# A change to a kernel

A Trainium2 kernel in raw Bass. Each change is traced through the code before it is run; then its result is given, and at the end why.

## The inputs

From the reference program:

~~~python
D_MODEL = 1024
BATCH = 1
SEQ = 512
DEPTH = 2
N_MEM = 256
N_MIXERS = 2
N_A = (DEPTH + 1) // 2
N_B = DEPTH // 2
MIX_WIDTH = D_MODEL
MEM_HEADS = 4
MEM_HEAD_DIM = MIX_WIDTH // 4 // MEM_HEADS
MEM_WIDTH = MEM_HEADS * MEM_HEAD_DIM
MIXER_WIDTH = MIX_WIDTH - MEM_WIDTH
GLA_HEADS = 4
GLA_DV = MIXER_WIDTH // GLA_HEADS
GLA_DK = GLA_DV // 2
GLA_HK = GLA_HEADS * GLA_DK
GLA_GATE_RANK = 16
GLA_GATE_TAU = 16.0
GLA_CHUNK = 64
GLA_IN = 2 * GLA_HK + MIXER_WIDTH + GLA_GATE_RANK + MEM_WIDTH + MIX_WIDTH
DIL_GROUPS = ((128, 1), (512, 4), (2048, 16))
DIL_HEADS = 6
DIL_HEAD_DIM = MIXER_WIDTH // DIL_HEADS
DIL_IN = len(DIL_GROUPS) * 3 * MIXER_WIDTH + MEM_WIDTH + MIX_WIDTH
ROPE_THETA = 500000.0
ROPE_DIM = DIL_HEAD_DIM // 4
NORM_EPS = 1e-6
CTX_LEN = 256
GRID_W = 64
HG_WIDTH = D_MODEL // 2
HG_DIM = 128
HG_HEADS = HG_WIDTH // HG_DIM
CHUNK = 64
DA_WIDTH = D_MODEL // 4
DA_HEADS = 4
DA_V = DA_WIDTH // DA_HEADS
DA_QK = DA_V // 2
Q_BLOCK = 128
FT_GROUPS = 4
def setup_inputs(seed=0):
    out = dict(first_inputs(seed))
    for name, value in second_inputs(seed + 1).items():
        if name != "x":
            out[name + "_2"] = value
    return out
def setup_inputs(seed=0):
    import zlib
    import numpy as np
    out = dict(_drawn_inputs(seed))
    spreads = {}
    factors = {'mem_norm_w': 8.0,
     'norm_w': 2.813,
     'b_gate': 2.694,
     'gla_norm_w': 5.505,
     'norm_g_2': 3.02,
     'hg_lb_logits_2': 8.0,
     'hg_onorm_2': 8.0,
     'da_subln_2': 8.0}
    for name, (base, spread) in spreads.items():
        noise = np.random.default_rng([zlib.crc32(name.encode()), seed]).standard_normal(out[name].shape)
        drawn = base * np.exp(spread * noise) if base else spread * noise
        out[name] = __import__('jax').numpy.asarray(drawn.astype(out[name].dtype))
    for name, factor in factors.items():
        out[name] = (out[name] * factor).astype(out[name].dtype)
    return out
~~~

## The kernel

This version passes the check below. Parts that the changes do not touch are left out, as marked.

~~~python
import math
import itertools
from collections import Counter
from contextlib import ExitStack
import numpy as np
import concourse.bass as bass
from concourse import mybir
F32 = mybir.dt.float32
F32R = mybir.dt.float32r
BF16 = mybir.dt.bfloat16
U16 = mybir.dt.uint16
U32 = mybir.dt.uint32
# ... lines 13 to 28 left out
CBASE = CW["dil"][0]
VROWS = [("mem_norm", 8), ("norm", 16), ("norm_g", 64), ("hg_onorm", 2), ("hg_lb", 16), ("c", 8), ("c_ctx", 8)]
VO = {}
_o = 0
for _n, _w in VROWS:
    VO[_n] = _o
    _o += _w
VTOT = _o
# ... lines 37 to 98 left out
    def add(self, kind, *key):
        self.count[kind] += 1
        self.steps.append((kind, self.count[kind], key))
        return self.count[kind]
# ... lines 103 to 120 left out
    def wait_ge(self, name, value):
        if self.met.get(name, 0) < value:
            self.met[name] = value
            self.o.wait_ge(self.sems(name), value)
# ... lines 125 to 179 left out
class Norm:
    def __init__(self, src, outs, col, g, b, need):
        self.src, self.outs, self.col, self.g, self.b, self.need = src, outs, col, g, b, need
        self.split, self.adds, self.los, self.tmps, self.n = len(outs) == 2, 0, 0, [], 0
        self.banks, self.until, self.hn, self.lo_col = (0, 1, 2, 3), (), None, col
class Head:
    def __init__(self, K, V, nt, q, dirs, v, outs, bufs, pair, turn, out):
        self.K, self.V, self.nt, self.q, self.dirs, self.v, self.outs, self.b = K, V, nt, q, dirs, v, outs, bufs
        self.pair, self.turn, self.out, self.need, self.vneed = pair, turn, out, [], []
        self.state, self.q_ready, self.steps, self.lv, self.am, self.slots = {}, {}, [], {}, {}, {}
        self.cum, self.kt, self.dec, self.begun, self.multiplied, self.ended, self.gneed = {}, {}, {}, False, False, False, None
def build(nc, A, out, dump=None):
    with ExitStack() as ctx:
        made = {}
        def sem(name):
            if name not in made:
                made[name] = ctx.enter_context(nc.semaphore("s_" + name))
            return made[name]
        PS = ctx.enter_context(nc.psum_tensor("PS", [128, 8, 512], F32))[:, :, :]
        top = [-(-nc.sbuf_base // 32) * 32]
        def at(name, offset, cols, dt=F32):
            return nc.alloc_sbuf_tensor_at(name, [128, cols], dt, offset=offset)[:, :]
        def sb(name, cols):
            top[0] += 4 * cols
            return at(name, top[0] - 4 * cols, cols)
        CON = sb("CON", CBASE)
# ... lines 206 to 215 left out
        HT = sb("HT", 8 * 768)
# ... lines 217 to 221 left out
        EX = sb("EX", 4096)
# ... lines 223 to 226 left out
        class Arena:
            def __init__(self, base=AR, size=ARN, at=0):
                self.at, self.base, self.size = at, base, size
            def get(self, cols):
                assert self.at + cols <= self.size, (self.at, cols, self.size)
                self.at += cols
                return self.base[:, self.at - cols:self.at]
        def con(name):
            lo, hi = CW[name]
            return CON[:, lo:hi]
# ... lines 237 to 239 left out
        HT3 = HT.rearrange("p (k n) -> p k n", k=8)
        G3 = EX.rearrange("p (i n) -> p i n", i=4)
        MX = EX[:, 0:2048].rearrange("p (i n) -> p i n", i=2)
        hk = lambda k: HT3[:, k, :]
        xt = lambda i: X3[:, i, :] if i < 4 else XC3[:, i - 4, :]
# ... lines 245 to 250 left out
        def vec(name, at_=0, n=8):
            return VEC[:, VO[name] + at_:VO[name] + at_ + n]
        def modcol(l, j, who):
            return MOD[:, 96 * l:96 * l + 96].rearrange("p (j k c) -> p j k c", j=6, k=8)[:, j, :, who]
        def gcol(l, j):
            return vec("norm_g", 32 * l + 8 * j)
# ... lines 257 to 261 left out
        bank = lambda b: PS[:, b, :]
        def banks(*ids):
            return Ring(*[bank(b) for b in ids])
        def pair(b):
            return PS[:, b:b + 2, :]
        P = Plan()
# ... lines 268 to 279 left out
        def fence():
            return P.add("fence")
        def load(src, kt, n, slot=None):
# ... lines 283 to 285 left out
            src = src if isinstance(src, list) else [(0, n, src)]
            v = wslots[slot][:, 0:kt * n].rearrange("p (k n) -> p k n", k=kt)
            loads = [(v[:, :, lo:lo + w], a if kt == 0 else a.rearrange("(k p) n -> p k n", p=128)) for lo, w, a in src]
# ... lines 289 to 292 left out
        def load_flat(ap, cols):
# ... lines 294 to 296 left out
            c = Chunk(slot, wslots[slot][:, 0:cols], (f"w{slot}", wloads[slot]), wuntil[slot], [(wslots[slot][:, 0:cols], ap)])
            P.add("load", c)
            return c
        def proj(out_, pairs, chunk, need, until, copies, free=(), beside=None, hold=False):
# ... lines 301 to 304 left out
            P.add("pj1", p)
            p.n = P.count["pj1"]
# ... lines 307 to 315 left out
        def proj_copies(p):
            P.add("pjc", p)
# ... lines 318 to 338 left out
        def norm_begin(v):
            v.n = P.add("norm1", v)
            v.hn = v.hn or hn_bufs
        def norm_end(v):
            assert P.add("norm2", v) == v.n
# ... lines 344 to 351 left out
        def norms(items):
            norm_begin(items[0])
            for i, v in enumerate(items):
                if i + 1 < len(items):
                    norm_begin(items[i + 1])
                done = norm_end(v)
            return done
        def dump_now(name, ap):
            if dump is not None:
                fence()
                P.add("dump", dump(name, ap), ap, P.count["fence"])
        VR, BR_, GR, LAMR, SC = (EX[:, 2048 + lo:2048 + hi] for lo, hi in ((0, 128), (128, 256), (256, 512), (512, 768), (768, 1024)))
        P.add("begin")
# ... lines 365 to 376 left out
        def mem_job(m, PB, PT, sring, tring, oring):
# ... lines 378 to 385 left out
            n = P.add("ma_x", m)
# ... lines 387 to 455 left out
        def project_out(BRv, nb, tiles, gain, extra, W, copies, finish, parts, same, need=None, r=None, between=None, free=()):
            def turned(i):
                points = []
                for a in range(0, nb, 4):
# ... lines 460 to 464 left out
                    cols = slice(128 * i, 128 * i + 128)
                    if i == tiles[0]:
                        t.eng = eng_of(a // 4 + i)
                        t.copies = [(HT3[:, k, cols], t.bk[:, 128 * (k - a):128 * (k - a) + 128], gain(k)) for k in range(a, b)]
                    else:
                        t.eng = "p"
                        per = b - a if same else 1
                        t.copies = [(parts.high[:, k:k + per, cols], parts.low[:, k:k + per, cols],
# ... lines 473 to 475 left out
                    P.add("turn", t)
                    eng = "a" if t.eng == "a" else "d"
                    turn_counts[eng] += 1
                    t.done = ("turn_" + eng, turn_counts[eng])
# ... lines 480 to 482 left out
            src = lambda k: HT3[:, k, :] if k < nb else extra[:, k - nb, :]
            def products(i, c):
                cols = slice(128 * i, 128 * i + 128)
                pairs = []
                for k in range(8):
                    if i == tiles[0] or k >= nb:
                        pairs.append((src(k)[:, cols], W[c].view[:, k, :]))
                    else:
                        h, l, wh, wl = parts.high[:, k, cols], parts.low[:, k, cols], parts.hi[c][k], parts.lo[c][:, k, :]
# ... lines 492 to 496 left out
            for i in tiles:
                points, got = got, turned(i + 1) if i + 1 in tiles else None
                ps, bs = [], []
                for c, w in enumerate(W):
                    b = 4 + (2 * i + c) % 4
                    steps = proj(bank(b), products(i, c), w, [*points, parts.ready[c]] if i != tiles[0] else points,
                                 out_until.get(b, ()), copies(i, c, bank(b)), free)
# ... lines 504 to 525 left out
        def gates_applied(BRv, G):
            ns = [P.add("ga", BRv[:, i, :], G[:, i, :]) for i in range(4)]
            return {i: ("ga_d", n) for i, n in enumerate(ns)}
        def modulation(l, halves, b, slots, width=512, more=lambda: None, started=False):
            if not started:
                P.add("mod_0", bank(b))
# ... lines 532 to 539 left out
            for c0 in range(0, count, 4):
                for q in range(4):
                    w = chunks[c0 + q]
                    n = P.add("mod_m", w, bank(b)[:, 128 * q:128 * q + 128], P.count["mod_0"], P.count["mod_d"], width)
# ... lines 544 to 550 left out
                P.add("mod_h", halves, bank(b), n)
                yield
                P.add("mod_t", halves, bank(b))
# ... lines 554 to 556 left out
                P.add("mod_d", l, c0, bank(b), width)
# ... lines 558 to 568 left out
        gbufs = [dict(E=ar.get(512), KT=ar.get(384), SP=ar.get(8 * 192), A=ar.get(256)) for _ in range(2)]
# ... lines 570 to 586 left out
        class SplitPiece:
# ... lines 588 to 600 left out
                    m = P.add("cvh", self.his[j], self.chunk.view[:, ks, :], self.chunk.ready, self.until)
                    m = P.add("cvl", self.his[j], self.lo[:, ks, :], self.chunk.view[:, ks, :], m)
                    self.ready = Chunk(self.chunk.slot, None, ("cv_d", m), (), ())
                del self.left[:groups]
            def used(self):
                split_until[self.p % 2] = (("pj", P.count["pj1"]),)
        split_until, splits = [(), ()], []
        def ahead(groups):
            if splits[-1:] and splits[-1].left:
                splits[-1].convert(groups)
        def next_split():
            if len(splits) < 13 and taken[0] < len(fetched):
                splits.append(SplitPiece(len(splits), fetched[taken[0]]))
        def split_piece():
            w = splits[-1]
            w.convert(4)
# ... lines 617 to 637 stand in the diff
        ths.append(norm_end(items[1]))
        fring = banks(5, 6)
        known = {}
        def steps_of(out_, pairs, w, need, dst, eng, scale=None, free=(), halves=True):
            j, bk, until = fring.take()
            o = out_(bk)
            for p in proj(o, pairs, w, need, until, [(eng, dst, o, scale)], free):
                if halves:
                    yield
            fring.done(j, *p.done)
            got.append(p.done[0])
            if not halves:
                yield
        got = []
        def since(n):
            return list({name: (name, max(v for m, v in got[n:] if m == name)) for name, _ in got[n:]}.values())
# ... lines 654 to 666 left out
        def next_norm():
            if len(ths) < 6:
                if len(ths) < 5:
                    norm_begin(items[len(ths) + 1])
                ths.append(norm_end(items[len(ths)]))
# ... lines 672 to 691 left out
        def low_gates():
            for h in range(4):
# ... lines 694 to 696 left out
                n = P.add("gl", h, bk[0:96, :], until, low_ready)
# ... lines 698 to 706 left out
        def projections():
            yield from memkv(0, ths[1], next_norm)
            next_norm()
            P.add("setup2")
            yield from memkv(1, ths[1], begin_split)
            split_until[1] = (("pj", P.count["pj1"]),)
# ... lines 713 to 737 left out
            P.add("ld", "x0", X3, A["x"].rearrange("o (i p) n -> p (o i) n", p=128), 0, (("pj", P.count["pj1"]),))
# ... lines 739 to 806 left out
        fence()
        P.add("ld", "mem", XC3, A["ctx_2"].rearrange("o (i p) n -> p (o i) n", p=128), P.count["fence"], ())
# ... lines 809 to 877 left out
        parts_load(0, (("fence", 4 * P.count["fence"]),))
        def then_normed(i, ps, bs):
            v = Norm(X3[:, i, :], DH, 128 * i, vec("norm", 8), None, [*ps[0].done, *ps[1].done, gated[3]])
            v.banks, v.hn, v.tmps = (2, 3), HN2, TMP2
            ths.append(v)
            norm_begin(v)
# ... lines 884 to 895 left out
        def rec_bufs(K, V, nt, nd, mask, early, late, products, weights, decays):
            TT = 128 * nt
            def own(get):
                return dict(SP=[Ring(get(nt * V)) for _ in range(nd)], QH=[Ring(get(TT)) for _ in range(nd)], DEC=[Ring(decays.pop()) for _ in range(nd)])
            both = dict(KH=Ring(early(TT)), KT=[Ring(early(K * nt)) for _ in range(nd)], mask_need=mask)
# ... lines 901 to 904 left out
            return [dict(both, **first), dict(both, **second)]
        def prepare(H, before=None):
# ... lines 907 to 909 left out
            for d, (k, lg, rev, order) in enumerate(H.dirs):
# ... lines 911 to 918 left out
                H.state[d] = dict(sp=sp[0:K, 0:nt * V].rearrange("p (i n) -> p i n", n=V), until=sp_until, at={})
                H.slots[d] = (jt, js, jq, jd)
                n = P.add("hp1", H, d, kh[0:K, 0:H.nt * 128], kh_until, dec, dec_until, qh[0:K, 0:nt * 128], qh_until)
# ... lines 922 to 928 left out
                for a in range(0, nt, 4):
                    e = min(nt, a + 4)
                    while H.turn.full():
                        yield
                    j, bk, until = H.turn.take()
                    m = P.add("hp3", H, d, a, e, kh, kt, bk, until, kt_until, ("hp_m", n))
                    H.turn.done(j, ("hp_v", m))
# ... lines 936 to 954 left out
            for g0 in range(0, len(H.steps), per):
                some = H.steps[g0:g0 + per]
                while H.turn.full():
                    yield
                j, bk, until = H.turn.take()
# ... lines 960 to 970 left out
                H.turn.done(j, ("hp_u", m))
# ... lines 972 to 988 left out
        def levels_begin(H, u):
# ... lines 990 to 993 left out
            H.lv[u] = dict(j=j, xb=xb, exped=("hl_e", n))
# ... lines 995 to 1059 left out
        def scale_cols(cols, l, j, gc):
            for who in range(2):
                n = P.add("cols", cols[who], modcol(l, j, who), gc)
            return cols, ("cols", n)
# ... lines 1064 to 1066 left out
        CL = pieces_of(MISC[:, 80:128], 8, 8, 16, 16)
        spilled = [16]
        P.add("ld", "spill", XSP[:, 0:4096], X, P.count["fence"], (("norm_s", P.count["norm2"]),))
        P.add("ld", "tables", DM, A["k_const"][:, CW["dil"][0]:CW["dil"][1]], P.count["fence"], ())
        normed = [("norm_m", 2 * P.count["norm2"])]
# ... lines 1072 to 1187 left out
                    j, tb, until = tring.take()
                    eng = eng_of(lo // 4)
                    turn_counts["t" + eng] += 1
                    m = P.add("da_t", a, n, lo, hi, tb, until, eng)
                    tring.done(j, ("da_c" + eng, turn_counts["t" + eng]))
                    groups.append(tring.until[j][0])
                SB.done(js, ("da_t", m))
                yield
                a.v = []
                for gg in range(3):
                    a.v += [V_[:, i + 1 - a.ns[gg] + j, 128 * gg:128 * gg + 128] for j in range(a.ns[gg])]
                j, ob, until = oring.take()
                m = P.add("da_o", a, n, groups, ob, until, BR2[:, i, 128 * h:128 * h + 128])
                oring.done(j, ("da_f", m))
                PTb.done(jt, ("da_o", m))
            qk_until[h % 2] = (("da_o", m),)
# ... lines 1204 to 1210 stand in the diff
        qm_done = memory_queries()
        thc = [norm_end(v) for v in ctx_norms]
        qk_until[1] = (("norm_t", 2 * P.count["norm2"]), *ths[3])
        sall_until[0] = (("norm_m", 2 * P.count["norm2"]),)
        mems = itertools.chain(*mem_jobs(1, QM2, BR2, PB2, PT2, tring, tring, tring, qm_done))
        for h in range(6):
            if h < 5:
                for _ in with_some(rounds([head_attend(h), head_project(h + 1)]), mems, 0.62):
                    pass
            else:
                for _ in with_some(head_attend(h), mems, 1):
                    next(gates, None)
        for _ in itertools.chain(mems, gates):
            pass
        last = (("pj", P.count["pj1"]),)
        wuntil.update({0: last, 1: last})
        W = out_weights(A["w_out"][1])
        P.add("ld", "spill", X, XSP[:, 0:4096], P.count["fence"], last)
        spilled[0] += 16
        fence()
        FW = AR[:, 0:1024]
        P.add("ld", "tables", FW, A["final_norm_w"].rearrange("(o n) -> o n", o=1).broadcast_to([128, 1024]), P.count["fence"], ())
# ... lines 1233 to 1235 left out
        def final_normed(i, ps, bs):
            n = P.add("fnorm", i, [*ps[0].done, *ps[1].done, gated[3]], EX[:, 0:1024])
            v = Norm(X3[:, i, :], [HDs[0], LTs[0]], 128 * i, cols[0], modcol(0, 0, 0), [cneed, ("fn_x", n)])
            v.banks, v.tmps = (2, 3), [AR[:, 25088 + 512 * c:25600 + 512 * c] for c in range(2)]
            ths.append(v)
            norm_begin(v)
# ... lines 1242 to 1251 left out
        projected = (("pj", P.count["pj1"]),)
        high_until = projected
        def residual_rows(GV, cl, dgs, l, j, gc, ring):
            for who in range(2):
                n = P.add("rr_c", cl[:, 8 * who:8 * who + 8], modcol(l, j, who), gc)
                for half in range(2):
                    m = P.add("rg", cl[:, 8 * who + 4 * half:8 * who + 4 * half + 4], dgs[half], n)
                yield
                for half in range(2):
                    j_, bk, until = ring.take()
                    eng = eng_of(half)
                    P.add("rr", GV[:, who, 512 * half:512 * half + 512], dgs[half], m - 1 + half, bk, until, eng)
                    rr_counts[eng] += 1
                    ring.done(j_, ("rr_" + eng, rr_counts[eng]))
            yield
        rr_counts = Counter()
        def add_normed(y, i, GV, need, junk):
            return "an_x", P.add("an", y, xt(i), GV[:, 0 if i < 4 else 1, :], need, junk)
        arp = con("arope").rearrange("p (c i a n) -> p c i a n", c=2, i=4, a=2)
# ... lines 1271 to 1277 stand in the diff
                if a.h == 3:
                    P.add("df_q", a, SQ)
            jobs = []
            for i in tiles:
                for h in range(4):
                    a = Att()
                    a.i, a.h, a.l = i, h, l
                    a.spans, a.k0, a.nk = ([(0, 512), (512, 768)], 0, 6) if i < 4 else ([(512, 768)], 4, 2)
                    n = len(jobs)
                    a.p, a.t = PAs[n % 2], PTds[n % 2]
                    a.maps = [a.p[:, 0:a.nk // 2, 256 * m:256 * m + 256] for m in range(2)]
                    f, o = h // 2, (h % 2) * 64
                    a.q = [QKT[o + 32 * m:o + 32 * m + 32, f, 128 * i:128 * i + 128] for m in range(2)]
                    a.k = [QKT[o + 32 * m:o + 32 * m + 32, 2 + f, :] for m in range(2)]
                    a.v = [DV[:, a.k0 + j, 64 * h:64 * h + 64] for j in range(a.nk)]
                    a.o, a.rows = BR[:, i, 512 + 64 * h:576 + 64 * h], BR[:, i, 512:768]
# ... lines 1294 to 1310 left out
        for l in range(2):
# ... lines 1312 to 1345 left out
            for at_, i in enumerate(order):
# ... lines 1347 to 1363 left out
                if both and at_ == 1:
                    for ks in (slice(0, 4), slice(4, 8)):
                        n = P.add("cvh", LXs[0][:, ks, :], HT3[:, ks, 512:768], ths[5][-1], ())
                        ctx_n = P.add("cvl", LXs[0][:, ks, :], HDs[0][:, ks, 512:768], HT3[:, ks, 512:768], n, (("pj", p.n),))
                if at_ in (3, 4):
                    W2.until = (("norm_t", 2 * P.count["norm2"]),)
# ... lines 1370 to 1378 left out
            n, need = P.count["fence"], (("norm_s", P.count["norm2"]),)
# ... lines 1380 to 1390 left out
            need = (("pj", P.count["pj1"]),)
            fence()
            for ks in (slice(0, 4), slice(4, 8)):
                for lo, other in ((0, LTs[l][:, ks, 0:256]), (256, LTs[l][:, ks, 256:512]), (512, LXs[l][:, ks, :])):
                    n = P.add("rj", HT3[:, ks, lo:lo + 256], HDs[l][:, ks, lo:lo + 256].bitcast(F32), other.bitcast(F32), need)
# ... lines 1396 to 1417 left out
            fence()
            n, ar.at = P.count["fence"], base
# ... lines 1420 to 1428 left out
            def late(cols, late_arenas=late_arenas):
                return [a for a in late_arenas if a.at + cols <= a.size][0].get(cols)
# ... lines 1431 to 1573 left out
            fence()
            for d in range(2):
                P.add("ld", "mask", hb[0]["mask"][d].bitcast(U16), A["k_mask"][:, 512 * d:512 * d + 512], P.count["fence"], ())
# ... lines 1577 to 1603 left out
            fence()
            n = P.count["fence"]
# ... lines 1606 to 1610 left out
            xneed = [("spill", spilled[0])]
# ... lines 1612 to 1621 left out
            GV, GF = (EX[:, 2048 * j:2048 * j + 2048].rearrange("p (c n) -> p c n", c=2) for j in range(2))
            tr = banks(0, 1)
            cols, cneed = scale_cols(CL[0:2], l, 4, gc(2))
            ON = vec("hg_onorm", l, 1)
            items = []
# ... lines 1627 to 1642 left out
            def convert(kind, b, c):
# ... lines 1644 to 1646 left out
                src = w.view[:, 2 * c - k0:2 * c - k0 + 2, :] if kind == "up" else w.view[:, :, 512 * c:512 * c + 512]
                j, wc, until = wcr.take()
                o = wc.rearrange("p (s k n) -> p s k n", s=2, k=2)
                n = P.add("cvh", o[:, 0], src, w.ready, until)
                n = P.add("cvl", o[:, 0], o[:, 1], src, n)
# ... lines 1652 to 1658 left out
            rows = itertools.chain(residual_rows(GV, CL[2], DGs, l, 2, gc(1), tr), residual_rows(GF, CL[3], DGs, l, 5, gc(3), tr))
            first_tile = 0
            def between(i, c, items=items, rows=rows):
                next(rows, None)
                if i and c:
                    norm_end(items[-1])
            def after_y(i, ps, bs, GV=GV, rows=rows, xneed=xneed, SQs=SQs, TMs=TMs, items=items, hn=hn, tmps=tmps, HH=HH, cols=cols, cneed=cneed, l=l):
                if i != first_tile:
                    next(rows, None)
# ... lines 1668 to 1675 left out
                n = P.add("rs", [bank(b) for b in bs], [p.n for p in ps], SQs, TMs, xt(i), GV[:, 0 if i < 4 else 1, :], [*gneed, *xneed])
                for b in bs:
                    out_until[b] = (("rs_t", 2 * n),)
                v = Norm(xt(i), HH, 128 * i, cols[i // 4], modcol(l, 3, i // 4), [cneed, ("rs_x", n)])
# ... lines 1680 to 1682 left out
                items.append(v)
                norm_begin(v)
            project_out(BR, 6, range(nt), lambda k, ON=ON, l=l: ON if k < 4 else SUBC[:, l:l + 1], FTT, W, lambda i, c, bk: [], after_y,
                        OutParts(f"OC{l}", W, 6, [WC_AT + 4 * 512 * j for j in range(12)], *HH), True, r=tr, between=between)
            for _ in rows:
# ... lines 1688 to 1695 left out
            ufree = {b_: [*tr.until[b_], *(("norm_m", 2 * items[-2].n),)] if b_ < 2 else [("norm_m", 2 * items[-2].n)] if b_ < 4 else list(out_until[b_]) for b_ in range(6)}
            for b_, j in zip((6, 7) if both else (4, 5, 6, 7), range(4)):
                drn.until[j] = (*out_until[b_], ("norm_m", 2 * items[-1].n)) if b_ > 5 else out_until[b_]
# ... lines 1699 to 1742 left out
            early_tiles = [("norm_h", items[3 if both else 2].los), ("norm_l", items[3 if both else 2].los)]
            cut = 512 if both else 384
            opening = [conv.pop(x) for x in work[:2]]
            for c, (j, o, ready) in enumerate(opening):
                up(c, o, [ready], [span_of(0, early_tiles, 0, cut)])
                if c == 0:
                    th = norm_end(items[-1])
# ... lines 1750 to 1754 left out
            for kind, b, c in sched[2:]:
# ... lines 1756 to 1776 left out
                elif c == 0:
# ... lines 1778 to 1781 left out
                    cols, cneed = scale_cols(CL[0:2], 1, 1, gcol(1, 0))
                    ths = [None] * 6
                    def ending(halves=halves, b=b, ja=ja, ac=ac, an=an, done={}, nu=tuple(x for b_ in (2, 3) for x in ufree[b_]), both=both, nt=nt, down=down,
                               Yf=Yf, GF=GF, fneed=fneed, yat=yat, JUNK=JUNK, hn1=hn1, cols=cols, cneed=cneed, ths=ths):
                        for i in range(nt + 3):
# ... lines 1787 to 1793 left out
                            if both and 2 <= i <= nt + 1:
                                v = Norm(xt(i - 2), [HDs[1], (LTs if i < 6 else LXs)[1]], 128 * (i - 2), cols[(i - 2) // 4], modcol(1, 0, (i - 2) // 4), [cneed, done[i - 2]])
                                v.lo_col, v.tmps = 128 * ((i - 2) % 4), [AR[:, 21504 + 512 * c:22016 + 512 * c] for c in range(2)]
                                v.banks, v.until, v.hn = (2, 3), nu, hn1
                                norm_begin(v)
# ... lines 1799 to 1811 left out
                    if not both:
                        for _ in follow:
                            pass
                    if both:
                        order, tring_until = list(range(6)), [tuple(ufree[4]), tuple(ufree[5])]
                        lring_until = [tuple(ufree[0]), tuple(ufree[1]), drn.until[0], drn.until[1]]
            dump_now(f"z{l}", X)
        P.add("stored")
        def pe_program(e):
            mm = lambda o, l, r, start, stop: e.o.matmul(o, l, r, start=start, stop=stop, skip_group_check=True)
            def turn(bk, ins):
                for i, a in enumerate(ins):
                    m = e.o.transpose(bk[0:a.shape[1], 128 * i:128 * i + a.shape[0]], a, ident[0:a.shape[0], 0:a.shape[0]])
                return m
            def group(o, pairs):
                for i, (l, r) in enumerate(pairs):
# ... lines 1828 to 1835 stand in the diff
            def norm2(n, v):
                for hf in range(2):
                    u = 2 * n - 1 + hf
                    e.wait_ge("norm_s", n)
                    e.wait_all(v.until)
                    e.wait_ge("norm_m", u - len(v.banks))
                    hn = v.hn[n % 2]
                    turn(bank(v.banks[(u - 1) % len(v.banks)]), [hn[:, 128 * (4 * hf + k):128 * (4 * hf + k + 1)] for k in range(4)]).then_inc(sem("norm_t"))
            def pj0(n, p):
                e.wait_all(p.need)
                e.wait_all(p.until)
                half = len(p.pairs) // 2
                for k in range(half):
                    mm(p.out, *p.pairs[k], k == 0, False)
            def pj1(n, p):
                half = len(p.pairs) // 2
# ... lines 1852 to 1859 left out
            def ma_t(n, m):
                e.wait_ge("ma_e", n)
                e.wait_all(m.tb_until)
                turn(m.tb, [m.p[:, 128 * j:128 * j + 128] for j in range(2)]).then_inc(sem("ma_t"))
# ... lines 1864 to 1867 left out
            def turn_(n, t):
                e.wait_all(t.need)
                e.wait_all(t.until)
                turn(t.bk, t.ins).then_inc(sem("turn_p"))
# ... lines 1872 to 1882 left out
            def mod_t(n, halves, t):
                e.wait_ge("mod_h", n)
                turn(t, [h[:, lo:lo + 128] for h in halves for lo in range(0, h.shape[1], 128)]).then_inc(sem("mod_t"))
            def gl(n, h, bk, until, ready):
# ... lines 1887 to 1890 left out
            def hp3(n, H, d, a, b, kh, kt, bk, until, kt_until, ready):
                e.wait_ge(*ready)
                e.wait_all(until)
                turn(bk, [kh[0:H.K, 128 * i:128 * i + 128] for i in range(a, b)]).then_inc(sem("hp_t"))
# ... lines 1895 to 1939 left out
            def g3(n, g, bk, until):
                e.wait_ge("g_o", n)
                e.wait_all(until)
                turn(bk, [g.lg[:, 128 * i:128 * i + 128] for i in range(4)]).then_inc(sem("g_t"))
# ... lines 1944 to 1952 left out
            def g5(n, g, to, until, u):
# ... lines 1954 to 1956 left out
                for c, o in to.items():
# ... lines 1958 to 1974 left out
            def qturn(n, ins, tb, until, ready, to, eng, free):
                e.wait_ge(*ready)
                e.wait_all(until)
                turn(tb, ins).then_inc(sem("qturn_p"))
# ... lines 1979 to 1984 left out
            def da_t(n, a, x, lo, hi, tb, until, eng):
                e.wait_ge("da_e", x)
                e.wait_all(until)
                turn(tb, [a.p[:, 128 * j:128 * j + 128] for j in range(lo, hi)]).then_inc(sem("da_t"))
# ... lines 1989 to 1996 left out
            def df_s(n, a):
                e.wait_ge("df_e", 2 * (n - 1))
                for lo, hi in a.spans:
                    b = 0 if lo == a.spans[0][0] else 1
                    for m_ in range(2):
                        m = e.o.matmul(bank(2 * m_ + b)[:, 0:hi - lo], a.q[m_], a.k[m_][:, lo:hi], start=True, stop=True)
                m.then_inc(sem("df_s"))
            def df_t(n, a):
# ... lines 2005 to 2007 left out
                for lo in range(0, a.nk, 4):
                    m = turn(bank(4 + lo // 4), [a.maps[0][:, j // 2, 128 * (j % 2):128 * (j % 2) + 128] for j in range(lo, min(a.nk, lo + 4))])
                m.then_inc(sem("df_t"))
            def df_o(n, a):
                e.wait_ge("df_c", n)
                group(bank(5)[:, 256:320], [(a.t[:, 128 * j:128 * j + 128], a.v[j]) for j in range(a.nk)]).then_inc(sem("df_o"))
# ... lines 2014 to 2026 left out
            def dn(n, o, ac, tk, bk, need, y, first, before):
                e.wait_all(need)
                for kk in range(2):
                    ah, al = ac[:, 0, kk, tk], ac[:, 1, kk, tk]
                    mm(bk, ah, o[:, 0, kk, :], kk == 0, False)
                    mm(bk, ah, o[:, 1, kk, :], False, False)
                    m = mm(bk, al, o[:, 0, kk, :], False, kk == 1)
                m.then_inc(sem("dn"))
            return dict(setup=setup, fence=fence, norm2=norm2, pj0=pj0, pj1=pj1, ma_s=ma_s, ma_t=ma_t, ma_o=ma_o, turn=turn_, mod_m=mod_m, mod_t=mod_t,
                        gl=gl, hp3=hp3, hp4=hp4, hl3=hl3, ho=ho, g3=g3, g4=g4, g5=g5, g6=g6, qturn=qturn, da_s=da_s, da_t=da_t, da_o=da_o, rr=rr, df_s=df_s,
                        df_t=df_t, df_o=df_o, up=up, dn=dn, dump=dumped(e))
        def act_program(e):
            def rstd(st, n, count, name, v):
                e.wait_ge(name, v)
                e.activation(st[:, n:2 * n], st[:, 0:n], ACT.Ln, scale=1.0 / count, bias=eps).then_inc(sem(name))
                e.wait_ge(name, v + 1)
# ... lines 2043 to 2050 stand in the diff
                    e.activation(CV[:, :, i], vec(name), ACT.Silu).then_inc(sem("cond"))
                for l in range(2):
                    e.wait_ge("set_d", LAM_AT[l])
                    e.activation(SC[:, 66:68], SC[:, 64:66], ACT.Exp).then_inc(sem("set_a"))
                e.wait_ge("set_d", LB_AT)
                e.activation(lbw[1], lbw[1], ACT.Exp).then_inc(sem("set_a"))
                e.activation(lbw[2], lbw[2], ACT.Exp).then_inc(sem("set_a"))
            def fence(n):
                e.o.drain().then_inc(sem("fence"))
                e.wait_ge("fence", 4 * n)
            def norm1(n, v):
                st = stat(0, 4, n)
                e.wait_all(v.need)
                e.wait_ge("norm_t", 2 * (n - 2))
                e.wait_ge("norm_s", n - 4)
                e.activation(v.hn[n % 2], v.src, ACT.Square, accum_out=st[:, 0:1]).then_inc(sem("norm_a"))
                rstd(st, 1, D, "norm_a", 3 * n - 2)
            def norm2(n, v):
# ... lines 2069 to 2077 left out
            def pj1(n, p):
                if not p.hold:
                    pjc(n, p)
            def pjc(n, p):
# ... lines 2082 to 2086 left out
            def ma_x(n, m):
# ... lines 2088 to 2091 left out
            def mod_h(n, halves, bk, m):
# ... lines 2093 to 2098 left out
                a.then_inc(sem("mod_h"))
            def ga(n, b, g):
                e.activation(g, g, ACT.Silu).then_inc(sem("ga_a"))
            def turn_(n, t):
# ... lines 2103 to 2112 left out
            def gl(n, h, bk, until, ready):
# ... lines 2114 to 2121 left out
            def hp1(n, H, d, kh, kh_until, dec, dec_until, qh, qh_until):
# ... lines 2123 to 2132 left out
            def hp3(n, H, d, a, b, kh, kt, bk, until, kt_until, ready):
# ... lines 2134 to 2217 left out
            def df_t(n, a):
                e.wait_ge("df_t", n)
                e.wait_ge("df_o", n - 2)
                for lo in range(0, a.nk, 4):
                    hi = min(a.nk, lo + 4)
                    m = e.activation(a.t[:, 128 * lo:128 * hi], bank(4 + lo // 4)[:, 0:128 * (hi - lo)], ACT.Copy)
# ... lines 2224 to 2236 left out
                e.activation(lg, lg, ACT.Ln).then_inc(sem("hl"))
            def hv(n, g, ready):
                e.wait_ge(*ready)
                e.activation(g, g, ACT.Silu).then_inc(sem("hv"))
            def cvh(n, hi, src, ready, until):
                e.wait_ge(*ready)
                e.wait_all(until)
                e.activation(hi, src, ACT.Copy).then_inc(sem("cv_a"))
            def gt(n, v, pg, pu, up_n, until, late, a_until):
                e.wait_ge("up", up_n)
                e.wait_all(until)
                e.activation(v, pg, ACT.Silu).then_inc(sem("gt_s"))
                if late:
                    gt_end(n, late, a_until)
            def gt_end(n, late, a_until):
                hi, lo, v, m, _ = late
# ... lines 2253 to 2266 stand in the diff
                copy(MISC[:, 4:9], bk[:, 384:389]).then_inc(sem("set_d"))
                e.wait_ge("set_d", 4)
            def setup2(n):
                for l in range(2):
                    ts(MISC[:, 7 + l:8 + l], MISC[:, 7 + l:8 + l], 1.0 - LIN[l], None, ALU.mult).then_inc(sem("set_d"))
                e.wait_ge("more", 16 * len(MORE_LOADS))
                for l in range(2):
                    a4 = LAMR[:, 128 * l:128 * l + 128].rearrange("p (a n) -> p a n", a=4)
                    s2 = SC[:, 0:64].rearrange("p (a n) -> p a n", a=2)
                    v = 6 + 4 * l
                    e.wait_ge("set_d", v)
                    tt(s2, a4[:, 0:4:2, :], a4[:, 1:4:2, :], ALU.mult).then_inc(sem("set_d"))
                    e.wait_ge("set_d", v + 1)
                    e.o.tensor_reduce(SC[:, 64:66], s2, AX, ALU.add).then_inc(sem("set_d"))
                    e.wait_ge("set_a", l + 1)
                    tt(SC[:, 68:69], SC[:, 66:67], SC[:, 67:68], ALU.subtract).then_inc(sem("set_d"))
                    e.wait_ge("set_d", v + 3)
                    ts(LB[:, l:l + 1], SC[:, 68:69], LIN[l], None, ALU.add).then_inc(sem("set_d"))
                L3 = vec("hg_lb", 0, 16).rearrange("p (d l a) -> p d l a", d=2, l=2)
# ... lines 2286 to 2304 left out
            def fence(n):
                e.o.drain().then_inc(sem("fence"))
                e.wait_ge("fence", 4 * n)
            def norm1(n, v):
                hn, st = v.hn[n % 2], stat(0, 4, n)
                e.wait_ge("norm_a", 3 * n)
                ts(hn, v.src, st[:, 1:2], None, ALU.mult).then_inc(sem("norm_s"))
            def norm2(n, v):
                for hf in range(2):
# ... lines 2314 to 2321 left out
                    tt(to, k3(bank(v.banks[(u - 1) % len(v.banks)])), gb, ALU.mult).then_inc(sem("norm_m"))
# ... lines 2323 to 2332 left out
            def pj1(n, p):
                if not p.hold:
                    pjc(n, p)
            def pjc(n, p):
# ... lines 2337 to 2347 left out
            def ma_x(n, m):
# ... lines 2349 to 2366 left out
            def ga(n, b, g):
                e.wait_ge("ga_a", n)
                tt(b, b, g, ALU.mult).then_inc(sem("ga_d"))
            def turn_(n, t):
# ... lines 2371 to 2398 left out
            def gl(n, h, bk, until, ready):
# ... lines 2400 to 2406 left out
            def hp1(n, H, d, kh, kh_until, dec, dec_until, qh, qh_until):
# ... lines 2408 to 2468 left out
                tt(M.rearrange("p (t n) -> p t n", t=2), L["S"], mk, ALU.mult).then_inc(sem("hl_z"))
# ... lines 2470 to 2504 left out
            def g5(n, g, to, until, u):
# ... lines 2506 to 2509 left out
                for c, r in to.items():
# ... lines 2511 to 2588 left out
            def cols(n, to, m, g):
                stt(to, m, 1.0, g, ALU.add, ALU.mult).then_inc(sem("cols"))
# ... lines 2591 to 2625 left out
            def df_o(n, a):
                e.wait_ge("df_o", n)
                copy(a.o, bank(5)[:, 256:320]).then_inc(sem("df_y"))
            def df_q(n, a, sq):
                st = stat(44, 8, n)
                e.wait_ge("df_y", 4 * n)
                tt(sq, a.rows, a.rows, ALU.mult).then_inc(sem("df_q"))
                e.wait_ge("df_q", 4 * n - 3)
                e.o.tensor_reduce(st[:, 0:4], sq.rearrange("p (h n) -> p h n", h=4), AX, ALU.add).then_inc(sem("df_q"))
            def df_f(n, a):
                e.wait_ge("df_q", 4 * n)
                v = a.rows.rearrange("p (h n) -> p h n", h=4)
# ... lines 2638 to 2648 left out
            def cvl(n, hi, lo, src, high, need=()):
                e.wait_ge("cv_a", high)
                e.wait_all(need)
                tt(lo, src, hi.bitcast(F32), ALU.subtract).then_inc(sem("cv_d"))
# ... lines 2653 to 2668 left out
            return dict(setup=setup, setup2=setup2, fence=fence, norm1=norm1, norm2=norm2, pj1=pj1, pjc=pjc, ma_x=ma_x, ma_t=ma_t, ma_f=ma_f, ga=ga, turn=turn_, mod_0=mod_0, mod_d=mod_d,
                        gl=gl, hp1=hp1, hp2=hp2, hp5=hp5, hl1=hl1, hl2=hl2, hl4=hl4, hoe=hoe, gz=gz, g1=g1, g2=g2, g4=g4, g5=g5, g7=g7, rope_d=rope_d, rope_a=rope_a, qturn=qturn,
                        da_x=da_x, da_t=da_t, da_o=da_o, fnorm=fnorm, rr_c=rr_c, rg=rg, rr=rr, cols=cols, an=an, rs=rs, df_x=df_x, df_w=df_w, df_o=df_o, df_q=df_q,
                        df_f=df_f, qzero=qzero, hg2=hg2, cvl=cvl, gt=gt, gt_end=gt_end, dn=dn, dump=dumped(e))
        def pool_program(e):
            tt = e.o.tensor_tensor
            def fence(n):
                e.o.drain().then_inc(sem("fence"))
                e.wait_ge("fence", 4 * n)
# ... lines 2678 to 2701 left out
                e.wait_ge(*L["exped"])
                for l in range(7):
                    v = lambda a: a.rearrange("p (n t h) -> p n t h", t=2, h=64 >> l)[:, :, 1 if rev else 0, :]
                    m = tt(v(x3[:, l, :]), v(x3[:, l, :]), v(k[:, 128 * i:128 * i + 256]), ALU.mult)
                m.then_inc(sem("hl_g"))
            def g2(n, g):
                e.wait_ge("g_e", n)
                e.wait_all(g.need)
                tt(g.q, g.q, g.E, ALU.mult).then_inc(sem("g_q"))
            def an(n, y, x, gv, need, junk):
                e.wait_ge("an_y", n)
                tt(x, x, y, ALU.add).then_inc(sem("an_x"))
            def rj(n, o, a, b, need):
                e.wait_all(need)
                tt(o, a, b, ALU.add).then_inc(sem("rj"))
            return dict(fence=fence, rj=rj, hp2=hp2, hl1=hl1, hl2=hl2, g2=g2, an=an, dump=dumped(e))
# ... lines 2718 to 2727 stand in the diff
                    e.o.dma_start(X3[:, 2 * i:2 * i + 2, :], A["x"][:, 256 * i:256 * i + 256, :].rearrange("o (i p) n -> p (o i) n", p=128)).then_inc(sem(f"x{i}"), 16)
                for to, src in MORE_LOADS:
                    e.o.dma_start(to, src).then_inc(sem("more"), 16)
            def load(n, c):
                e.wait_all(c.until)
                for to, src in c.loads:
                    e.o.dma_start(to, src).then_inc(sem(c.ready[0]), 16)
            def ld(n, name, to, src, fences, need):
                e.wait_ge("fence", 4 * fences)
                e.wait_all(need)
                e.o.dma_start(to, src).then_inc(sem(name), 16)
            def dump_(n, to, src, fences):
                e.wait_ge("fence", 4 * fences)
                e.o.dma_start(to, src).then_inc(sem("dump"), 16)
            def store(n, i, done):
                e.wait_ge(*done)
                e.o.dma_start(out[0, 128 * i:128 * i + 128, :], X3[:, i, :]).then_inc(sem("out"), 16)
            def stored(n):
                e.wait_ge("out", 64)
                e.wait_ge("dump", 16 * P.count["dump"])
            return dict(begin=begin, setup=setup, inputs=inputs, load=load, ld=ld, dump=dump_, store=store, stored=stored)
        def dumped(e):
            def wait(n, to, src, fences):
                e.wait_ge("dump", 16 * n)
            return wait
        rows = {"mem_norm": A["mem_norm_w"].rearrange("(a n) -> a n", n=128),
                "norm": A["norm_w"].rearrange("l (a n) -> (l a) n", n=128),
                "norm_g": A["norm_g_2"].rearrange("l g (a n) -> (l g a) n", n=128),
                "hg_onorm": A["hg_onorm_2"],
                "hg_lb": A["hg_lb_logits_2"].rearrange("d l (a n) -> (d l a) n", n=128),
# ... lines 2758 to 2765 stand in the diff
                        (GR[1:2, 192:256], gw[:, 0:64]), (GR[2:3, 128:256], gw[:, 64:192])]
        CONST_LOADS += [(GR[3:5, 128 + 64 * h_:192 + 64 * h_], sub) for h_ in range(2)]
        MORE_LOADS = [(CON[:, 136:CBASE], A["k_const"][:, 136:CBASE])]
        MORE_LOADS += [(LAMR[:, 128 * l:128 * l + 128],
                         A["da_lambda_2"][l:l + 1].rearrange("o a n -> o (a n)").broadcast_to([128, 128])) for l in range(2)]
        CONST_N = 16 * len(CONST_LOADS)
        lbw = [SC[:, 128 + 8 * i:136 + 8 * i].rearrange("p (d a) -> p d a", d=2) for i in range(6)]
        LAM_AT, LB_AT = (8, 12), 17
        DEC_N = {(id(k_[0]), k_[1]): n_ for kind, n_, k_ in P.steps if kind == "hp1"}
        for engine, wrap, program in ((nc.tensor, Queue, pe_program), (nc.scalar, ActQueue, act_program),
                                      (nc.vector, Queue, dve_program), (nc.gpsimd, Queue, pool_program), (nc.sync, Queue, sp_program)):
            handlers = program(wrap(engine, sem))
            for kind, n, key in P.steps:
                if kind in handlers:
                    handlers[kind](n, *key)
_INS = ["x", "mem", "mem_norm_w", "norm_w", "w_memkv", "w_out", "w_in_a", "w_gate_up", "b_gate", "gla_norm_w",
        "w_in_b", "final_norm_w", "c_2", "ctx_2", "c_ctx_2", "w_mod_2", "b_mod_2", "norm_g_2", "w_in_2", "w_out_2",
        "hg_lb_logits_2", "hg_onorm_2", "da_lambda_2", "da_subln_2", "w_ffn_in_2", "w_ffn_out_2"]
def kernel(**inputs):
# ... lines 2785 to 2789 left out
    arrays, A = {}, {}
    for name in _INS:
        a = _np.ascontiguousarray(inputs[name])
        arrays[f"in_{name}"] = a
        A[name] = nc.dram_tensor(f"in_{name}", a.shape, _mybir.dt.from_np(a.dtype), kind="ExternalInput").ap()
    for name, a in zip(("k_const", "k_dft", "k_dftc", "k_mask", "k_gla"), shape_tables()):
        arrays[name] = a
        A[name] = nc.dram_tensor(name, a.shape, _mybir.dt.from_np(a.dtype), kind="ExternalInput").ap()
# ... lines 2798 to 2801 left out
~~~

## The check

Each version is built for the chip and then run in the instruction-level simulator with its race detector on. The run must end, and the outputs must be finite and agree with the reference within bounds. A version can fail by a data race, a semaphore race, a deadlock, NaN or inf, wrong values, a read of memory that it has not written, or a refusal by the build. The simulator fills memory that was never written with NaN and refuses most reads of bytes that still belong to an earlier tile.

## Change 1, to the kernel above

~~~diff
--- before.py
+++ after.py
@@ -617,21 +617,21 @@
             piece()
             next_split()
             return w
+        items = [Norm(MX[:, i, :], [HT3], 512 + 128 * i, vec("mem_norm"), None, [("mem", 32)]) for i in range(2)]
+        for v in items:
+            norm_begin(v)
+        P.add("setup")
         fetch()
         fetch()
-        P.add("setup")
         P.add("inputs")
         P.add("ld", "tables", WGU[0:16, :], A["w_gate_up"].rearrange("o a n -> (o a) n"), 0, ())
         P.add("ld", "tables", R64, A["k_gla"][:, 0:512].bitcast(F32), 0, ())
         P.add("ld", "tables", CAUSAL, A["k_gla"][:, 512:576], 0, ())
         mods = modulation(0, MODH, 7, [1] * 12, started=True)
         P.add("mod_0", bank(7))
-        items = [Norm(MX[:, i, :], [HT3], 512 + 128 * i, vec("mem_norm"), None, [("mem", 16)]) for i in range(2)]
         items += [Norm(X3[:, i, :], [HA, LA[:, i]], 128 * i, vec("norm"), None, [(f"x{i // 2}", 16)]) for i in range(4)]
         for v in items[2:]:
             v.lo_col, v.tmps = 0, [gbufs[0]["SP"][:, 512 * c:512 * c + 512] for c in range(2)]
-        for v in items[:2]:
-            norm_begin(v)
         P.add("gz", [b["A"] for b in gbufs])
         ths = [norm_end(items[0])]
         norm_begin(items[2])
@@ -1204,7 +1204,7 @@
         gates = gate_job(lring)
         interleave([head_project(0)], 1)
         cols, cneed = scale_cols(CL[0:2], 0, 1, gcol(0, 0))
-        ctx_norms = [Norm(xt(i), [HT3], 128 * i, cols[1], modcol(0, 0, 1), [cneed, ("mem", 32)]) for i in (4, 5)]
+        ctx_norms = [Norm(xt(i), [HT3], 128 * i, cols[1], modcol(0, 0, 1), [cneed, ("mem", 48)]) for i in (4, 5)]
         for v in ctx_norms:
             v.banks, v.until, v.hn = (1, 2), sall_until[0], HN2
             norm_begin(v)
@@ -1271,7 +1271,7 @@
         cs64 = con("cs64")
         RATE, FILL, MODS = ((1, 2, 2, 1), (1.4, 2.5, 2.5, 1)), ((0.45, 0.69), (0, 0.92)), (1.4, 1.4, 2.2, 2.6)
         FLOW = 0.64, 0.93
-        xneed = [("mem", 32)]
+        xneed = [("mem", 48)]
         def attention_stage(l, tiles, QKT, DV, BR, PAs, PTds, SQ, fill):
             def product(a):
                 P.add("df_o", a)
@@ -1828,8 +1828,9 @@
                     m = mm(o, l, r, i == 0, i == len(pairs) - 1)
                 return m
             def setup(n):
+                e.wait_ge("mem", 32)
                 e.wait_ge("const", CONST_N)
-                turn(bank(0), [VR[0:VTOT, :], BR_[0:96, :], GR[0:4, 0:96], GR[0:5, 128:256]]).then_inc(sem("set_pe"))
+                turn(bank(7), [VR[0:VTOT, :], BR_[0:96, :], GR[0:4, 0:96], GR[0:5, 128:256]]).then_inc(sem("set_pe"))
             def fence(n):
                 e.o.drain().then_inc(sem("fence"))
                 e.wait_ge("fence", 4 * n)
@@ -2043,8 +2044,6 @@
                 e.activation(st[:, n:2 * n], st[:, n:2 * n], ACT.Exp, scale=-0.5).then_inc(sem(name))
             def begin(n):
                 e.preload(ACT.Ln)
-            def setup(n):
-                e.wait_ge("const", CONST_N)
             def setup2(n):
                 for i, name in enumerate(("c", "c_ctx")):
                     e.wait_ge("set_d", 1)
@@ -2253,14 +2252,14 @@
                 e.wait_ge("gt_m", m)
                 e.wait_all(a_until)
                 e.activation(hi, v, ACT.Copy).then_inc(sem("gt_h"))
-            return dict(begin=begin, setup=setup, setup2=setup2, fence=fence, norm1=norm1, norm2=norm2, pj1=pj1, pjc=pjc, ma_x=ma_x, mod_h=mod_h, ga=ga, turn=turn_, gl=gl, hp1=hp1, hp3=hp3,
+            return dict(begin=begin, setup2=setup2, fence=fence, norm1=norm1, norm2=norm2, pj1=pj1, pjc=pjc, ma_x=ma_x, mod_h=mod_h, ga=ga, turn=turn_, gl=gl, hp1=hp1, hp3=hp3,
                         hl1=hl1, ho=ho, g1=g1, g3=g3, g6=g6, qturn=qturn, da_x=da_x, da_t=da_t, fnorm=fnorm, rr=rr, an=an, rs=rs, df_x=df_x, df_t=df_t, df_q=df_q,
                         hg=hg, hq=hq, hl=hl, hv=hv, cvh=cvh, gt=gt, gt_end=gt_end, dump=dumped(e))
         def dve_program(e):
             tt, ts, stt, copy = e.o.tensor_tensor, e.o.tensor_scalar, e.o.scalar_tensor_tensor, e.o.tensor_copy
             def setup(n):
                 e.wait_ge("set_pe", 1)
-                bk = bank(0)
+                bk = bank(7)
                 copy(VEC[:, 0:VTOT], bk[:, 0:VTOT]).then_inc(sem("set_d"))
                 copy(BMOD, bk[:, 128:224]).then_inc(sem("set_d"))
                 copy(MISC[0:96, 0:4], bk[0:96, 256:260]).then_inc(sem("set_d"))
@@ -2718,10 +2717,9 @@
         def sp_program(e):
             def begin(n):
                 e.o.dma_start(MX, A["mem"].rearrange("o (i p) n -> p (o i) n", p=128)).then_inc(sem("mem"), 16)
-                for to, src in CONST_LOADS[:1]:
-                    e.o.dma_start(to, src).then_inc(sem("const"), 16)
+                e.o.dma_start(*CON_LOAD).then_inc(sem("mem"), 16)
             def setup(n):
-                for to, src in CONST_LOADS[1:]:
+                for to, src in CONST_LOADS:
                     e.o.dma_start(to, src).then_inc(sem("const"), 16)
             def inputs(n):
                 for i in range(2):
@@ -2758,8 +2756,8 @@
                 "c": A["c_2"].rearrange("o (a n) -> (o a) n", n=128),
                 "c_ctx": A["c_ctx_2"].rearrange("(a n) -> a n", n=128)}
         gw, sub = A["gla_norm_w"], A["da_subln_2"]
-        CONST_LOADS = [(CON[:, 0:136], A["k_const"][:, 0:136])]
-        CONST_LOADS += [(VR[VO[n_]:VO[n_] + w_, :], rows[n_]) for n_, w_ in VROWS]
+        CON_LOAD = CON[:, 0:136], A["k_const"][:, 0:136]
+        CONST_LOADS = [(VR[VO[n_]:VO[n_] + w_, :], rows[n_]) for n_, w_ in VROWS]
         CONST_LOADS += [(BR_[0:96, :], A["b_mod_2"].rearrange("l (a n) -> (l a) n", n=128)),
                         (GR[0:4, 0:96], A["b_gate"].rearrange("o (a n) -> (o a) n", n=96)),
                         (GR[0:1, 128:256], gw[:, 0:128]), (GR[1:2, 128:192], gw[:, 128:192]),
~~~

### Trace

1. The hunks, in order.
 - Plan: the two `MX` norms are built and begun before `P.add("setup")`. `setup` moves ahead of both `fetch()` calls. The need becomes `("mem", 32)`.
 - `ctx_norms`: `mem` 32 becomes 48.
 - `xneed`: `mem` 32 becomes 48.
 - PE `setup`: gains `wait_ge("mem", 32)`, and its transposes go to bank 7 instead of bank 0.
 - ACT: `setup`, with its `const` wait, is removed from the code and from the dict.
 - DVE `setup`: reads bank 7.
 - SP: `begin` sends `MX` and `CON_LOAD`, both on `mem`. `setup` sends every entry of `CONST_LOADS`.
 - Tables: the `CON[:, 0:136]` entry leaves `CONST_LOADS` and becomes `CON_LOAD`.

2. Names in the plan. `norm_begin` reads `hn_bufs` through a closure. The old first call stood a few visible lines lower, with no assignment to that name in between, so it already exists. `items` is assigned before `items +=`. The counts stay 1 and 2 for the `MX` norms and 3 onward for the `x` norms, so `assert P.add("norm2", v) == v.n` holds for `items[0]`, then `items[1]`.

3. Can the wait `mem >= 32` be met too early, since two DMAs share one semaphore? The Trainium skill's DMA page warns that a partial count can be filled by the other transfer's engines. Here the two transfers give 16 + 16, and 32 is the sum, so every increment of both must have arrived. No reader uses 16 any longer: `items[:2]` waits for 32, and so does PE. The third increment comes from the `ctx_2` load, whose `ld` waits `fence` at 4 × its count. All four fencing engines stand before that fence, and PE and ACT have met `mem >= 32` by then. The third transfer therefore cannot contribute to 32; its readers need 16 × 3 = 48, as the two edited lines say. Other `mem` waits, if any lie in omitted lines, are not visible.

4. `const` count. `CONST_N = 16 * len(CONST_LOADS)` is computed after the list is shortened, and SP `setup` sends the whole list. Sent and awaited counts agree. `CON_LOAD` is a pair in the order `to, src`, and `dma_start(*CON_LOAD)` takes it in that order. It is assigned before the engine programs run, although the SP function only names it.

5. What did ACT's removed wait protect? Its first visible user is `rstd`, with `bias=eps`. If `eps` lies in `CON[:, 0:136]`, the bytes come from `CON_LOAD`. ACT `norm1` runs `e.wait_all(v.need)`, that is `mem >= 32`, before `Square` and before `rstd`, so both `MX` and `CON` have landed. The definition of `eps` is left out, but the old code had waited for nothing beyond `const` and `mem` 16 either, and columns from 136 onward arrive under `more`. Rows in `VR`, `BR_` and `GR` are read by PE, which keeps its `const` wait. ACT's own reading of `VEC` in `setup2` waits `set_d`. The removed wait leaves no visible reader open.

6. First trips by hand.
 - ACT: `norm1` n=1 waits `mem` 32, `norm_t` -2, `norm_s` -3; it writes `hn[1]`, and `norm_a` reaches 3. For n=2, `norm_t` 0 and `norm_s` -2 pass, it writes `hn[0]`, and `norm_a` reaches 6.
 - DVE: `norm1` n=1 waits `norm_a` 3 and raises `norm_s` to 1; n=2 waits 6 and raises it to 2. Then `setup` waits `set_pe` 1.
 - PE: `setup` waits `mem` 32 and `const`, then raises `set_pe`.
 - SP: `begin` and `setup` wait on nothing.
 No engine waits on a later step of a waiting engine, so no cycle forms. For n=3, ACT waits `norm_t` 2, which PE raises in `norm2` n=1, placed earlier in the plan.

7. With DVE's `norm1` now ahead of its `setup`, does PE `norm2` overwrite the table transposes? `norm_s >= 1` no longer implies that the copies out of the table bank are done, so bank 0 would have been exposed: u=1 writes `bank(v.banks[0])`, which is 0. The transposes are now in bank 7, while default norms use banks 0 to 3. PE writing bank 0 while DVE reads bank 7 involves different banks, which the Trainium skill's PSUM page says do not collide.

8. Does anything else touch bank 7 early? `P.add("mod_0", bank(7))` is a DVE step after DVE `setup`, which ends with `e.wait_ge("set_d", 4)` after four increments. The four reads are complete before it. PE's `mod_m` carries `P.count["mod_0"]` as its argument; that handler's wait is left out. Independently, projections need `ths`, raised by DVE `norm2` steps that stand after `setup` on the same queue. ACT's `mod_h` follows `mod_m`.

9. Do the transposes leave written-bits in bank 7 that upset the modulation sums? The `mod_m` flags are left out. If `mod_0` clears the bank to zero and the products add, the skill's PSUM page gives the same answer whether a bit is set (adds to 0) or clear (overwrites). If the products begin with a start flag, the bits are cleared. The later rounds, after `mod_d`, also meet bits left by earlier PE writes, so this state is not new to the loop.

10. Reads of bank 7 against what was written. `VTOT` = 8+16+64+2+16+8+8 = 122. Transposes give columns 0:122, 128:224, 256:260 on 96 partitions, and 384:389. The copies read exactly 0:122, 128:224, `[0:96, 256:260]` and 384:389. All four lie within one bank, 512 columns wide, so no unwritten element is read.

11. `VEC` before use. DVE `norm2` multiplies by `vec("mem_norm")`; it comes after `setup` and its `set_d` 4 wait. `norm1` reads only `st` and `v.src`. PE's identity is needed first in `setup`, behind `mem` 32, and `norm2` follows on the same queue.

12. Weight loads now follow the constants on SP; their `ready` counts belong to separate semaphores, `wq0` and `wq2`, so only timing moves. The scratch `hn` could overlap `VR` only if the old ACT `Square`, which waited just for `const` and `mem` 16, had already raced with PE's reads.

13. Weighing: no fault is found. The riskiest new access is PE `norm2` writing bank 0 before DVE has copied the tables, closed by `turn(bank(7), ...)` together with `bk = bank(7)`. The shared `mem` count is closed by waiting for the full 32 and then 48. The forecast is a pass, the remaining doubt lying in omitted `mem` waits and the `mod_m` lines.

Verdict before the run: it passes the check (chance of passing: 88 in 100).

### Result

The version passed the check. It also gave the right result on a Trainium2 chip.

## Why change 1 passed

A near version failed with a data race:

~~~text
PsumBankConflict: PSUM bank conflict (core 0): DVE READ(PS) and the earlier PE WRITE(PS) both use PSUM bank 0, partitions 0-31, and nothing orders them: the earlier instruction is PE instruction #8 and engine DVE is only synchronized with PE instructions through #4.
Prior Instruction I-328 :  PE Matmult out=[dt.float32@PS_set+384:[[4096, 128], [1, 128]]] in=[dt.float32@CON_49_set:[[1544, 128], [1, 128]], dt.float32@EX_60_set+3456:[[4096, 128], [1, 128]]] start_tensor_calc=True stop_tensor_calc=True is_transpose=True tile_size=(128, 128) tile_position=(0, 0)  update:S[s_norm_t]++1
[cut]
~~~

From that version to this one:

~~~diff
--- before.py
+++ after.py
@@ -1831,5 +1831,5 @@
                 e.wait_ge("mem", 32)
                 e.wait_ge("const", CONST_N)
-                turn(bank(0), [VR[0:VTOT, :], BR_[0:96, :], GR[0:4, 0:96], GR[0:5, 128:256]]).then_inc(sem("set_pe"))
+                turn(bank(7), [VR[0:VTOT, :], BR_[0:96, :], GR[0:4, 0:96], GR[0:5, 128:256]]).then_inc(sem("set_pe"))
             def fence(n):
                 e.o.drain().then_inc(sem("fence"))
@@ -2260,5 +2260,5 @@
             def setup(n):
                 e.wait_ge("set_pe", 1)
-                bk = bank(0)
+                bk = bank(7)
                 copy(VEC[:, 0:VTOT], bk[:, 0:VTOT]).then_inc(sem("set_d"))
                 copy(BMOD, bk[:, 128:224]).then_inc(sem("set_d"))
~~~

The place most likely to break was the PSUM bank holding the transposed tables. In the old kernel `P.add("setup")` came before the first `norm_begin`. DVE copied the tables out of bank 0, met `e.wait_ge("set_d", 4)`, and only then raised `norm_s`. PE `norm2` waits `norm_s`, so it could not write bank 0 before the copies had ended.

Change 1 begins both `MX` norms before `setup`. DVE now raises `norm_s` first, and PE can pass `e.wait_ge("norm_s", n)` while DVE has still to read the tables. The first `norm2` half writes `bank(v.banks[0])`, which is bank 0. The line that keeps this right is `turn(bank(7), ...)`, with `bk = bank(7)` in DVE `setup`.

The near version differs only in keeping bank 0 in those two lines. Its message names the pair: a DVE read of `PS`, and PE instruction #8, which updates `s_norm_t`. The four table transposes and the four of that half make eight; `set_pe` orders DVE only through #4. The deciding rule, that two engines may not use the same quadrant (32 partitions) of one PSUM bank unordered, stands in the message and in the Trainium skill's PSUM page. The near version on the chip: not run.

The trace in hindsight. The forecast was right. Step 7 decided it: it saw that `norm_s >= 1` no longer implies finished copies, named bank 0 as exposed, and closed it with bank 7; the near run confirms the first half, and the pass the second. Recounted: `VTOT` is 122, and `mem` reaches 32 after two loads and 48 after three. Steps 5, 8 and 9 leaned on left-out lines for `eps`, for `mod_m`'s waits and for its flags. The pass settles in the simulator, and the right chip result supports, that none of these broke this version.

To carry over. When a step is moved ahead of another on one engine, list what its semaphore used to imply about the step it passed, and check each PSUM bank whose reuse rested on that implication.
